# A change to a kernel

A Trainium2 kernel in Tile. Each change is traced through the code before it is run; then its result is given, and at the end why.

## The inputs

From the reference program:

~~~python
D_MODEL = 1024
BATCH = 1
SEQ = 512
DEPTH = 1
DEC_BATCH = 8
DEC_SEQ = 4
PAST_LEN = 4096
PAGE_SIZE = 128
HG_HEADS = 4
HG_DK = 128
HG_DV = 128
HG_CHUNK = 64
MLA_HEADS = 4
QK_NOPE = 128
QK_ROPE = 64
V_DIM = 128
Q_LORA = 768
KV_LORA = 256
ROPE_THETA = 10000.0
Q_BLOCK = 128
D_FF = 2816
EPS = 1e-6
HG_KW = HG_HEADS * HG_DK
HG_WIDTH = HG_HEADS * HG_DV
MLA_WIDTH = MLA_HEADS * V_DIM
MIX_WIDTH = HG_WIDTH + MLA_WIDTH
IN_SIZES = (HG_KW, HG_KW, HG_WIDTH, HG_WIDTH, Q_LORA, KV_LORA, QK_ROPE)
IN_WIDTH = sum(IN_SIZES)
IN_OFFSETS = [int(v) for v in np.cumsum(IN_SIZES)[:-1]]
N_NORMS = 6
kernel_name = "hymba_hgrn2_mla_macaron_step"
_drawn_inputs = setup_inputs
def setup_inputs(seed: int = 0) -> dict:
    key = jax.random.key(seed)
    ks = jax.random.split(key, 20)
    n_pages = PAST_LEN // PAGE_SIZE
    n_used = DEC_BATCH * n_pages
    n_pool = (5 * n_used) // 4
    nrm = lambda k, shape, s: jax.random.normal(k, shape, dtype=jnp.float32) * s
    page_table = jax.random.permutation(ks[5], n_pool)[:n_used].reshape(DEC_BATCH, n_pages).astype(jnp.int32)
    return {
        "x_prompt": nrm(ks[0], (BATCH, SEQ, D_MODEL), 1.0),
        "x_sample": nrm(ks[1], (DEC_BATCH, DEC_SEQ, D_MODEL), 1.0),
        "cache_kv_latent": nrm(ks[2], (DEPTH, n_pool, PAGE_SIZE, KV_LORA), 1.0),
        "cache_k_rope": nrm(ks[3], (DEPTH, n_pool, PAGE_SIZE, QK_ROPE), 1.0),
        "state_hgrn": nrm(ks[4], (DEPTH, DEC_BATCH, HG_HEADS, HG_DK, HG_DV), 0.5),
        "page_table": page_table,
        "hgrn_lb_logits": nrm(ks[6], (DEPTH + 1, HG_KW), 0.5),
        "norm_g": 1.0 + nrm(ks[7], (DEPTH, N_NORMS, D_MODEL), 0.1),
        "w_ffn_gate": nrm(ks[8], (DEPTH, 2, D_MODEL, D_FF), D_MODEL ** -0.5),
        "w_ffn_up": nrm(ks[9], (DEPTH, 2, D_MODEL, D_FF), D_MODEL ** -0.5),
        "w_ffn_down": nrm(ks[10], (DEPTH, 2, D_FF, D_MODEL), D_FF ** -0.5),
        "w_in": nrm(ks[11], (DEPTH, D_MODEL, IN_WIDTH), D_MODEL ** -0.5),
        "q_norm_g": 1.0 + nrm(ks[12], (DEPTH, Q_LORA), 0.1),
        "w_q_up": nrm(ks[13], (DEPTH, Q_LORA, MLA_HEADS, QK_NOPE + QK_ROPE), Q_LORA ** -0.5),
        "kv_norm_g": 1.0 + nrm(ks[14], (DEPTH, KV_LORA), 0.1),
        "w_kv_up": nrm(ks[15], (DEPTH, KV_LORA, MLA_HEADS, QK_NOPE + V_DIM), KV_LORA ** -0.5),
        "hg_norm_g": 1.0 + nrm(ks[16], (DEPTH, HG_DV), 0.1),
        "w_out": nrm(ks[17], (DEPTH, MIX_WIDTH, D_MODEL), MIX_WIDTH ** -0.5),
    }
def setup_inputs(seed=0):
    import zlib
    import numpy as np
    out = dict(_drawn_inputs(seed))
    spreads = {}
    factors = {'cache_k_rope': 3.51, 'q_norm_g': 3.498}
    for name, (base, spread) in spreads.items():
        noise = np.random.default_rng([zlib.crc32(name.encode()), seed]).standard_normal(out[name].shape)
        drawn = base * np.exp(spread * noise) if base else spread * noise
        out[name] = __import__('jax').numpy.asarray(drawn.astype(out[name].dtype))
    for name, factor in factors.items():
        out[name] = (out[name] * factor).astype(out[name].dtype)
    return out
~~~

## The kernel

This version passes the check below. Parts that the changes do not touch are left out, as marked.

~~~python
import numpy as np
from contextlib import ExitStack, contextmanager
import concourse.bass as bass
import concourse.tile as tile
from concourse import mybir
from concourse._compat import with_exitstack
F32 = mybir.dt.float32
F32R = mybir.dt.float32r
BF16 = mybir.dt.bfloat16
I32 = mybir.dt.int32
U8 = mybir.dt.uint8
AF = mybir.ActivationFunctionType
ALU = mybir.AluOpType
AX = mybir.AxisListType
P = 128
D = 1024
KD = D // P
TP = 512
NB = 8
NT = 4
TS = NB * NT
T = TP + TS
HS = (256, T - 256)
HM = max(HS)
DFF = 2816
NF = DFF // P
FCH = (((0, 8), (8, 7), (15, 7)), ((0, 6), (6, 6), (12, 5), (17, 5)))
NH = 4
R = 256
RD = 64
QL = 768
KQ = QL // P
PAST = 4096
PAGE = 128
NPG = PAST // PAGE
ROWS = 8
NBLK = PAST * NB // (P * ROWS)
EPS = 1e-6
SCALE = 1.0 / float(np.sqrt(192.0))
NEG = -1e30
STAG = 3
PTB, PEB, QNB = 2, 2, 1
QB, DRATE = 1, 0.9
KHB, CHB, STB = 2, 2, 1
NAT_D, NAT_N = 8, 8
POOL_D, POOL_M, POOL_N = 4, 4, 4
LEVELS = (64, 32, 16, 8, 4, 2, 1)
C_ID, C_COS, C_SIN, C_RST, C_CAUS, C_NEW, C_VB, C_P8 = np.cumsum([0, 128, T, T, T, 128, TS, NB]).tolist()
C_W = C_P8 + 1
V_QG, V_KVG, V_HGG, V_LB = 48, 54, 56, 57
V_N = 65
def _constants():
# ... lines 53 to 55 left out
    pos = np.concatenate([np.arange(TP), PAST + np.tile(np.arange(NT), NB)]).astype(np.float32)
# ... lines 57 to 83 left out
):
    nc = tc.nc
    sb = ctx.enter_context(tc.tile_pool(name="sb", bufs=1))
    act = ctx.enter_context(tc.tile_pool(name="act", bufs=1))
    pp = ctx.enter_context(tc.tile_pool(name="pp", bufs=1, space=bass.MemoryType.PSUM))
    dr = ctx.enter_context(tc.tile_pool(name="dr", bufs=1, space=bass.MemoryType.DRAM))
    cur = [sb]
    def table(name):
        tc.keep_in_program_order(nc.scalar.preload_act_table_set(name))
    halves = (slice(0, HS[0]), slice(HS[0], T))
    BOTH = (0, 1)
    def mk(shape, dt, tag, bufs=1, pool=None):
        return (pool or cur[-1]).tile(shape, dt, name=tag, tag=tag, bufs=bufs)
    @contextmanager
    def scope(name):
        with tc.tile_pool(name=name, bufs=1) as p_:
            cur.append(p_)
            yield p_
            cur.pop()
    def ps(name, tag="ps"):
        return pp.tile([P, 512], F32, name=name, tag=tag, bufs=4)
    def f32(ap):
        return ap.bitcast(F32)
    def actslot(name, x, dt=F32, shape=None):
        return mk(shape or [P, KD, HS[x]], dt, name + "ab"[x], pool=act)
    ident = mk([P, P], F32, "ident")
    nc.scalar.dma_start(ident, cf[:, C_ID : C_ID + P])
    h = [actslot("h", x) for x in BOTH]
    def hslices(lo, n):
        out = []
        for x in BOTH:
            o = halves[x].start
            a, b = max(lo, o), min(lo + n, halves[x].stop)
            if a < b:
                out.append((x, slice(a - o, b - o), slice(a - lo, b - lo)))
        return out
# ... lines 120 to 131 left out
    ones = mk([P, P], F32, "ones")
# ... lines 133 to 139 left out
    lb = mk([P, NH], F32, "lb")
    lb1 = mk([P, NH], F32, "lb1")
# ... lines 142 to 146 left out
    with scope("cst"):
# ... lines 148 to 162 left out
        nc.vector.tensor_scalar(out=lb1, in0=lb, scalar1=-0.5, scalar2=0.5, op0=ALU.mult, op1=ALU.add)
        nc.vector.tensor_tensor(lb, lb, lb1, op=ALU.add)
# ... lines 165 to 179 left out
        nc.gpsimd.tensor_copy(msk, mskf)
    def gcol(j):
        return gv[:, j : j + 1]
    def split(hi, lo, src):
        nc.scalar.copy(hi, src)
        nc.vector.tensor_tensor(lo, src, f32(hi), op=ALU.subtract)
    def tmp(tag, n, bufs=2, pool=sb):
        return mk([P, HM], F32, tag, bufs, pool=pool)[:, :n]
    def sumsq(srcs):
        n = srcs[0].shape[-1]
        acc = tmp("ssq", n)
        for k, s in enumerate(srcs):
            if k == 0:
                nc.scalar.activation(acc, s, AF.Square)
            else:
                q = tmp("sq1", n)
                nc.scalar.activation(q, s, AF.Square)
                nc.vector.tensor_tensor(acc, acc, q, op=ALU.add)
        return allsum(acc)
    def allsum(acc):
        pr = ps("pr")
        n = acc.shape[-1]
        nc.tensor.matmul(pr[:, :n], ones, acc, start=True, stop=True)
        return pr[:, :n]
    def rstd(out, ss, n, r=None):
        t = tmp("rs_t", out.shape[-1])
        if r is None:
            nc.scalar.activation(t, ss, AF.Ln, scale=1.0 / n, bias=epst)
            nc.scalar.activation(out, t, AF.Exp, scale=-0.5)
        else:
            nc.vector.tensor_tensor(t, r, r, op=ALU.mult)
            nc.vector.scalar_tensor_tensor(t, ss, 1.0 / n, t, op0=ALU.mult, op1=ALU.mult)
            nc.scalar.activation(t, t, AF.Ln, scale=1.0, bias=epst)
            nc.scalar.activation(t, t, AF.Exp, scale=-0.5)
            nc.vector.tensor_tensor(out, t, r, op=ALU.mult)
    def scaled_split(hi, lo, src, g):
        nc.scalar.mul(hi, src, g)
        nc.vector.scalar_tensor_tensor(lo, src, g, f32(hi), op0=ALU.mult, op1=ALU.subtract)
    def make_u(norm, x):
        h_ = actslot("uh", x, F32R)
        l_ = actslot("ul", x, F32R)
        r = tmp("rn" + "ab"[x], HS[x], 1)
        for k in range(KD):
            scaled_split(h_[:, k], l_[:, k], h[x][:, k], gcol(norm * 8 + k))
        rstd(r, sumsq([h[x][:, k] for k in range(KD)]), D)
        return h_, l_, r
    wcnt = [0, 0]
    def weight(srcs, kt, bufs=0):
        w = mk([P, 8, P], F32, "wraw", 3, pool=sb)
        if bufs:
            wh = mk([P, 8, P], F32R, "whx", bufs)
            wl = mk([P, 8, P], F32R, "wlx", bufs)
        else:
            wh = mk([P, 8, P], F32R, "wh", 2, pool=sb)
            wl = mk([P, 8, P], F32R, "wl", 2, pool=sb)
        n = P // len(srcs)
        for i, s in enumerate(srcs):
            nc.sync.dma_start(w[:, :kt, i * n : (i + 1) * n], s)
        wcnt[0] += 1
        nc.scalar.copy(wh[:, :kt], w[:, :kt])
        eng = nc.gpsimd if wcnt[1] and wcnt[0] % POOL_D < wcnt[1] else nc.vector
        eng.tensor_tensor(wl[:, :kt], w[:, :kt], f32(wh[:, :kt]), op=ALU.subtract)
        return wh, wl, kt
    def mm3(out, pairs):
        n = 0
        last = 3 * len(pairs) - 1
        for (ah, al), (bh, bl) in pairs:
            for a, b in ((ah, bh), (ah, bl), (al, bh)):
                nc.tensor.matmul(out, a, b, start=n == 0, stop=n == last)
                n += 1
    def gemm(wt, act_):
        wh, wl, kt = wt
        acc = ps("acc", "acc")
        n = act_[0].shape[-1]
        mm3(acc[:, :n], [((wh[:, k], wl[:, k]), (act_[0][:, k], act_[1][:, k])) for k in range(kt)])
        return acc[:, :n]
    def wcols(w, k0, kt, c0, n=P):
        return w[k0 * P : (k0 + kt) * P, c0 : c0 + n].rearrange("(k p) f -> p k f", p=P)
    def scale_sq(acc, mT, d, g, norm):
        q = acc if d == 0 else tmp("sq1", acc.shape[-1])
        nc.scalar.activation(q, mT[:, d], AF.Square)
        if d:
            nc.vector.tensor_tensor(acc, acc, q, op=ALU.add)
        nc.scalar.mul(mT[:, d], mT[:, d], g[:, norm * 8 + d : norm * 8 + d + 1])
    def post(x, mT, acc, r):
        s = tmp("s_post", HS[x])
        rstd(s, allsum(acc), D, r)
        for k in range(0, KD, 2):
            ks = slice(k, k + 2)
            nc.vector.tensor_tensor(mT[:, ks], mT[:, ks], s[:, None, :].broadcast_to([P, 2, HS[x]]), op=ALU.mult)
            nc.vector.tensor_tensor(h[x][:, ks], h[x][:, ks], mT[:, ks], op=ALU.add)
    def ffn(i, n_pre, n_post, xs):
        u = {x: make_u(n_pre, x) for x in xs}
        r2 = {}
        for x in xs:
            r2[x] = tmp("rh" + "ab"[x], HS[x], 1, cur[-1])
            nc.vector.tensor_scalar_mul(r2[x], u[x][2], 0.5)
        mT = {x: actslot("m", x) for x in xs}
        for c, (f0, nf) in enumerate(FCH[i]):
            hh = {x: mk([P, FCH[i][0][1], HS[x]], F32R, "hh" + "ab"[x]) for x in xs}
            hl = {x: mk([P, FCH[i][0][1], HS[x]], F32R, "hl" + "ab"[x]) for x in xs}
            for j in range(nf):
                f = f0 + j
                wg_ = weight([wcols(w_g[i], 0, KD, f * P)], KD)
                ga = {x: gemm(wg_, u[x]) for x in xs}
                wu_ = weight([wcols(w_u[i], 0, KD, f * P)], KD)
                up = {x: gemm(wu_, u[x]) for x in xs}
                for x in xs:
                    s = tmp("sil", HS[x], 3, cur[-1])
                    t = tmp("sit", HS[x], 2, cur[-1])
                    nc.vector.tensor_tensor(s, ga[x], r2[x], op=ALU.mult)
                    nc.scalar.activation(t, s, AF.Tanh)
                    nc.vector.scalar_tensor_tensor(s, t, 1.0, s, op0=ALU.add, op1=ALU.mult)
                    nc.vector.tensor_tensor(s, s, up[x], op=ALU.mult)
                    split(hh[x][:, j], hl[x][:, j], s)
                yield
            last = c == len(FCH[i]) - 1
            if last:
                table("natural_log_exp_and_others")
                sacc = {x: tmp("ssm" + "ab"[x], HS[x], 1, cur[-1]) for x in xs}
            groups = [(d,) for d in range(KD)] if not last or len(xs) == 1 else [(d,) for d in range(KD - STAG)] + [tuple(range(KD - STAG, KD))]
            for grp in groups:
                wts = {d: weight([wcols(w_d[i], f0, nf, d * P)], nf, bufs=STAG if len(grp) > 1 else 0) for d in grp}
                for x in xs:
                    for d in grp:
                        acc = gemm(wts[d], (hh[x], hl[x]))
                        if c == 0:
                            nc.scalar.copy(mT[x][:, d], acc)
                        else:
                            nc.vector.tensor_tensor(mT[x][:, d], mT[x][:, d], acc, op=ALU.add)
                        if last:
                            scale_sq(sacc[x], mT[x], d, gq, n_post)
                yield
        for x in xs:
            post(x, mT[x], sacc[x], u[x][2])
    with scope("ffn0"):
        for _ in ffn(0, 0, 1, BOTH):
            pass
    wcnt[1] = POOL_M
    U = [make_u(2, x) for x in BOTH]
    hsp = [dr.tile([P, KD, HS[x]], F32, name="hsp%d" % x, tag="hsp%d" % x) for x in BOTH]
    for x in BOTH:
        nc.sync.dma_start(hsp[x], h[x])
    oT = [actslot("m", x) for x in BOTH]
    def unspill(x):
        h[x] = actslot("h", x)
        nc.sync.dma_start(h[x], hsp[x])
    dK = ctx.enter_context(tc.tile_pool(name="dk", bufs=1))
    qsT = mk([P, 3, NB, NT, NH], F32, "qsT", pool=dK)
    kss = mk([P, 3, TS], F32, "kss", pool=dK)
    cns = mk([TS, R], F32, "cns", pool=dK)
    q2 = qsT.rearrange("p j b t h -> p j (b t h)")
    def project(x):
        unspill(x)
        oh = actslot("uh", x, F32R)
        ol = actslot("ul", x, F32R)
        for k in range(KD):
            split(oh[:, k], ol[:, k], oT[x][:, k])
        mT = actslot("m", x)
        sacc = tmp("ssp", HS[x], 1, dK)
        for d in range(KD):
            acc = gemm(weight([wcols(w_o, 0, KD, d * P)], KD), (oh, ol))
            nc.scalar.copy(mT[:, d], acc)
            scale_sq(sacc, mT, d, gv, 3)
            yield
        post(x, mT, sacc, None)
    def store(x):
        for i in range(5):
            n = P if i < 4 else TS
            for x_, src, dst in hslices(i * P, n):
                if x_ != x:
                    continue
                m = src.stop - src.start
                yt = mk([P, D], F32, "yt", 2)
                for q in range(2):
                    py = ps("py")
                    for k in range(4):
                        nc.tensor.transpose(py[:m, k * P : (k + 1) * P], h[x][:, 4 * q + k, src], ident)
                    nc.scalar.copy(yt[:m, q * 512 : (q + 1) * 512], py[:m])
                nc.sync.dma_start(y_p[i * P + dst.start : i * P + dst.stop, :] if i < 4 else y_s, yt[:m])
    with scope("mix"):
        Kh = mk([P, 3, T], F32R, "ha", pool=act)
        Kl = mk([P, 3, T], F32R, "hb", pool=act)
# ... lines 363 to 365 left out
        Cnh = mk([P, 4, R], F32R, "Cnh")
        Cnl = mk([P, 4, R], F32R, "Cnl")
        qh = [mk([P, KQ, HS[x]], F32R, "qh%d" % x) for x in BOTH]
        ql = [mk([P, KQ, HS[x]], F32R, "ql%d" % x) for x in BOTH]
        s_q = [mk([P, HS[x]], F32, "s_q%d" % x) for x in BOTH]
        def zgemm(srcs):
            w = weight(srcs, KD)
            return [gemm(w, U[x]) for x in BOTH]
        def rope(dst, src):
            sw = mk([P, T], F32, "rp_sw")
            for a in range(4):
                b = a ^ 1
                nc.scalar.copy(sw[32 * a : 32 * a + 32], src[32 * b : 32 * b + 32])
            nc.vector.tensor_tensor(sw, sw, sinT, op=ALU.mult)
            nc.vector.tensor_tensor(dst, src, cosT, op=ALU.mult)
            nc.vector.tensor_tensor(dst, dst, sw, op=ALU.add)
        with scope("kv"):
            zc = mk([P, 2, T], F32, "zc")
            s_kv = mk([P, T], F32, "s_kv")
            for j in range(2):
                a = zgemm([wcols(w_in, 0, KD, 2816 + j * P)])
                for x, hs in enumerate(halves):
                    nc.scalar.copy(zc[:, j, hs], a[x])
            a = zgemm([wcols(w_in, 0, KD, 3072, RD)] * 2)
            krz = mk([P, T], F32, "krz")
            krT = mk([P, T], F32, "krT")
            for x, hs in enumerate(halves):
                nc.vector.tensor_tensor(krz[:, hs], a[x], U[x][2], op=ALU.mult)
            ssqa = [mk([P, HS[x]], F32, "ssqq%d" % x) for x in BOTH]
            def cq(j):
                a = zgemm([wcols(w_in, 0, KD, 2048 + j * P)])
                for x in BOTH:
                    scaled_split(qh[x][:, j], ql[x][:, j], a[x], gcol(V_QG + j))
                    q = tmp("sq1", HS[x])
                    nc.scalar.activation(ssqa[x] if j == 0 else q, a[x], AF.Square)
                    if j:
                        nc.vector.tensor_tensor(ssqa[x], ssqa[x], q, op=ALU.add)
            for j in range(3):
                cq(j)
            for x, hs in enumerate(halves):
                rstd(s_kv[:, hs], sumsq([zc[:, j, hs] for j in range(2)]), R, U[x][2])
            ckT = mk([P, 2, T], F32, "ckT")
            for j in range(2):
                nc.vector.scalar_tensor_tensor(ckT[:, j], zc[:, j], gcol(V_KVG + j), s_kv, op0=ALU.mult, op1=ALU.mult)
                split(Kh[:, j], Kl[:, j], ckT[:, j])
            rope(krT, krz)
            split(Kh[:, 2], Kl[:, 2], krT)
            for j in range(3, KQ):
                cq(j)
            for x in BOTH:
                rstd(s_q[x], allsum(ssqa[x]), QL, U[x][2])
            for i in range(5):
                n = P if i < 4 else TS
                po = ps("po")
                for j, (s, m) in enumerate(((ckT[:, 0], P), (ckT[:, 1], P), (krT[0:RD], RD))):
                    nc.tensor.transpose(po[:n, j * P : j * P + m], s[:, i * P : i * P + n], ident[:m, :m])
                cn = mk([P, R + RD], F32, "cn", 2)
                nc.scalar.copy(cn[:n], po[:n, : R + RD])
                if i < 4:
                    split(Cnh[:, i], Cnl[:, i], cn[:, :R])
                else:
                    nc.vector.tensor_copy(cns, cn[:n, :R])
                dst = (ckv_p[i * P : (i + 1) * P], kr_p[i * P : (i + 1) * P]) if i < 4 else (ckv_s, kr_s)
                nc.sync.dma_start(dst[0], cn[:n, :R])
                nc.sync.dma_start(dst[1], cn[:n, R:])
            for j in range(2):
                nc.vector.tensor_copy(kss[:, j], ckT[:, j, TP:])
            nc.vector.tensor_copy(kss[0:RD, 2], krT[0:RD, TP:])
        def hgrn(hd):
            def zcol(z, off):
                a = zgemm([wcols(w_in, 0, KD, off + hd * P)])
                for x, hs in enumerate(halves):
                    nc.vector.tensor_tensor(z[:, hs], a[x], U[x][2], op=ALU.mult)
# ... lines 439 to 441 left out
            nc.scalar.activation(sg, q, AF.Tanh, scale=0.5)
            nc.vector.scalar_tensor_tensor(q, sg, 1.0, q, op0=ALU.add, op1=ALU.mult)
# ... lines 444 to 447 left out
            nc.scalar.activation(f, k, AF.Tanh, scale=0.5)
            nc.vector.tensor_scalar(out=f, in0=f, scalar1=lb1[:, hd : hd + 1], scalar2=lb[:, hd : hd + 1], op0=ALU.mult, op1=ALU.add)
            nc.vector.tensor_scalar(out=k, in0=f, scalar1=-0.5, scalar2=0.5, op0=ALU.mult, op1=ALU.add)
# ... lines 451 to 466 left out
            nc.scalar.activation(sg, gt, AF.Tanh, scale=0.5)
            nc.vector.scalar_tensor_tensor(gt, sg, 1.0, gt, op0=ALU.add, op1=ALU.mult)
            A = mk([P, 4, P], F32, "g_A")
# ... lines 470 to 472 left out
            for l, m in enumerate(LEVELS + (0,)):
                if m:
                    n = (T if m <= 2 else TP) // (2 * m)
                    E = mk([P, T], F32, "g_E", 2)
                    X = mk([P, T], F32, "g_X", 2)
                    def v4(t):
                        return t[:, : n * 2 * m].rearrange("p (n t m) -> p n t m", t=2, m=m)
# ... lines 480 to 505 left out
            nc.vector.scalar_tensor_tensor(k, k, 2.0, kd, op0=ALU.mult, op1=ALU.mult)
# ... lines 507 to 515 left out
            nc.vector.tensor_scalar_mul(q, q, 0.5)
# ... lines 517 to 520 left out
            S = None
            for c in range(4):
# ... lines 523 to 533 left out
                S = S2
# ... lines 535 to 554 left out
        with scope("hg"):
# ... lines 556 to 559 left out
            hgc = mk([P, 1], F32, "hgc")
            nc.vector.tensor_scalar_mul(hgc, gcol(V_HGG), 0.5)
            for hd in range(NH):
                hgrn(hd)
        with scope("at2"):
# ... lines 565 to 568 left out
            wkv = actslot("uh", 1, F32, [P, 2, 1024])
            nc.sync.dma_start(wkv, w_kv.rearrange("(k p) f -> p k f", p=P))
            for g in range(2):
                pu = ps("pu")
                for i in range(2):
                    for j in range(2):
                        nc.tensor.transpose(pu[:, (2 * i + j) * P : (2 * i + j + 1) * P], wkv[:, j, (2 * g + i) * 256 : (2 * g + i) * 256 + P], ident)
                split(ukh[:, 2 * g : 2 * g + 2, :], ukl[:, 2 * g : 2 * g + 2, :], pu.rearrange("p (h r) -> p h r", h=2))
            wv = wkv.rearrange("p k (h c) -> p k h c", h=NH)[:, :, :, P:]
            for j in range(2):
                split(uvh[:, j], uvl[:, j], wv[:, j])
# ... lines 580 to 582 left out
            Q = [(qh[x], ql[x]) for x in BOTH]
            with scope("rp"):
# ... lines 585 to 595 left out
            att = ExitStack()
            att.enter_context(scope("at3"))
            qlt = {}
            def prep(hd, x):
                w = weight([wq[:, :, hd, :P]], KQ)
                a = gemm(w, Q[x])
                n = HS[x]
                qn = tmp("qn", n, 1, cur[-1])
                qnh = mk([P, HM], F32R, "qnh", QNB)[:, :n]
                qnl = mk([P, HM], F32R, "qnl", QNB)[:, :n]
                nc.vector.tensor_tensor(qn, a, s_q[x], op=ALU.mult)
                split(qnh, qnl, qn)
                if hd % 2 == 0:
                    qlt[x, hd // 2] = actslot(("ul", "uh")[hd // 2], 1, F32R, [P, 2, 2, 2, n])
                qlr = qlt[x, hd // 2][:, hd % 2]
                for j in range(2):
                    a = ps("acc", "acc")
                    js = slice(j * P, (j + 1) * P)
                    mm3(a[:, :n], [((ukh[:, hd, js], ukl[:, hd, js]), (qnh, qnl))])
                    split(qlr[:, 0, j], qlr[:, 1, j], a[:, :n])
                    if x == 1:
                        nc.scalar.copy(qsT[:, j, :, :, hd], a[:, n - TS : n].rearrange("p (b t) -> p b t", b=NB))
            def soft(hd, x):
# ... lines 619 to 623 left out
                for qt in (q0, q0 + 1):
                    qs = slice(qt * P, (qt + 1) * P)
                    ls = slice((qt - q0) * P, (qt - q0 + 1) * P)
                    N = (qt + 1) * P
# ... lines 628 to 640 left out
                for qt in (q0, q0 + 1):
                    N = (qt + 1) * P
# ... lines 643 to 679 left out
            def flush():
                for g in pend:
                    next(g, None)
                pend.clear()
            def attend(hd, x, mid=None):
                sv = soft(hd, x)
                if mid:
                    mid()
                flush()
                v = value(hd, x, sv)
                next(v)
                pend.append(v)
# ... lines 692 to 697 left out
            for hd in range(NH):
                attend(hd, 1, (lambda: prep(hd + 2, 1)) if hd < 2 else None)
                for _ in range(2):
                    next(pj, None)
            flush()
            for _ in pj:
                pass
            att.close()
    with scope("dec"):
# ... lines 707 to 713 left out
        def decode_prep():
            for j in range(10):
                for g in range(4):
                    src = q2[(j % 4) * 32 : (j % 4) * 32 + 32, j // 4]
                    if g % 2:
                        nc.scalar.copy(qrep[g * 32 : g * 32 + 32, j], src)
                    else:
                        nc.vector.tensor_copy(qrep[g * 32 : g * 32 + 32, j], src)
# ... lines 722 to 750 left out
        slots = ("uhb", "ulb", "hb")
        def decode():
            for b in range(NB):
# ... lines 754 to 758 left out
                for i in range(2):
# ... lines 760 to 814 left out
                    for c in range(16):
                        if c % 2 == 0:
                            ch = mk([P, 2, R], F32R, "ch", CHB)
                            cl = mk([P, 2, R], F32R, "cl", CHB)
# ... lines 819 to 856 left out
        wcnt[1] = POOL_N
        decode_prep()
        decode_new()
        ga, gb = decode(), ffn(1, 4, 5, (0,))
# ... lines 861 to 869 left out
        for _ in ga:
            pass
        decode_end()
        gp = project(1)
        while gp or gb:
            if gb and next(gb, gb) is gb:
                gb = None
            if gp and next(gp, gp) is gp:
                gp = None
    wcnt[1] = 0
    with scope("fin"):
        store(0)
        for _ in ffn(1, 4, 5, (1,)):
            pass
        store(1)
_OUTS = [
# ... lines 886 to 911 left out
def kernel(**inputs):
# ... lines 913 to 917 left out
    args = [nc.dram_tensor(n, a.shape, mybir.dt.from_np(a.dtype), kind="ExternalInput").ap() for n, a in arrays.items()]
    for i, (shape, _) in enumerate(_OUTS):
        args.append(nc.dram_tensor(f"out_{i}", shape, F32, kind="ExternalOutput").ap())
# ... lines 921 to 925 left out
~~~

## The check

Each version is built for the chip and then run in the instruction-level simulator with its race detector on. The run must end, and the outputs must be finite and agree with the reference within bounds. A version can fail by a data race, a semaphore race, a deadlock, NaN or inf, wrong values, a read of memory that it has not written, or a refusal by the build. The simulator fills memory that was never written with NaN and refuses most reads of bytes that still belong to an earlier tile. Tile gives a tile its slot at its first write; tiles of one tag take their slots in the order in which the code first writes them, while other ready work may be reordered; a deadlock over slots is found when the kernel is built. The race detector takes semaphore waits and drains, with what follows from them, as order. Queue order serves between TensorE's matmuls and transposes, except in the row-tile case below; on another engine it does not order a compute instruction's write after an earlier compute instruction's read, whatever the distance. It also counts as data races, when nothing orders them, two engines on one PSUM bank and 32-partition quadrant, reads included; two matmuls from different row tiles of one tiling mode into one bank and quadrant; and two Pool instructions in which different Q7 cores both read or both write the same 16 partitions, the cores being counted from each operand's start partition. A wait on an engine's compute instruction covers its earlier compute instructions. Most reads of SBUF or PSUM bytes last written under another tensor's name are refused, padding included.

## Change 1, to the kernel above

~~~diff
--- before.py
+++ after.py
@@ -38,12 +38,18 @@
 EPS = 1e-6
 SCALE = 1.0 / float(np.sqrt(192.0))
 NEG = -1e30
-STAG = 3
+STAG = 4
+PJ, PJU = ((0, 0, 0, 0), (2, 2, 2, 9)), 0
+NPS, PRT = {"ps": 4, "acc": 4, "pr": 1}, "ps"
+USQ, PPOOL = (), 2
+JOBS = (0, 1, 2, 6, 7, 8, 3, 4, 5)
+CQ, NST = (0, 0, 0, 0, 3), 3
+FILL = (3, (6,), 8)
 PTB, PEB, QNB = 2, 2, 1
-QB, DRATE = 1, 0.9
-KHB, CHB, STB = 2, 2, 1
+QB, DRATE = 1, 0.8
+KHB, STB = 2, 1
 NAT_D, NAT_N = 8, 8
-POOL_D, POOL_M, POOL_N = 4, 4, 4
+POOL_D, POOL_M, POOL_N, POOL_E, POOL_F = 4, 4, 4, 0, 4
 LEVELS = (64, 32, 16, 8, 4, 2, 1)
 C_ID, C_COS, C_SIN, C_RST, C_CAUS, C_NEW, C_VB, C_P8 = np.cumsum([0, 128, T, T, T, 128, TS, NB]).tolist()
 C_W = C_P8 + 1
@@ -88,20 +94,19 @@
     pp = ctx.enter_context(tc.tile_pool(name="pp", bufs=1, space=bass.MemoryType.PSUM))
     dr = ctx.enter_context(tc.tile_pool(name="dr", bufs=1, space=bass.MemoryType.DRAM))
     cur = [sb]
-    def table(name):
-        tc.keep_in_program_order(nc.scalar.preload_act_table_set(name))
+    nc.scalar.preload_act_table_set("natural_log_exp_and_others")
     halves = (slice(0, HS[0]), slice(HS[0], T))
     BOTH = (0, 1)
     def mk(shape, dt, tag, bufs=1, pool=None):
         return (pool or cur[-1]).tile(shape, dt, name=tag, tag=tag, bufs=bufs)
     @contextmanager
     def scope(name):
-        with tc.tile_pool(name=name, bufs=1) as p_:
+        with tc.tile_pool(name=name, bufs=1, reuse_waits="tile") as p_:
             cur.append(p_)
             yield p_
             cur.pop()
     def ps(name, tag="ps"):
-        return pp.tile([P, 512], F32, name=name, tag=tag, bufs=4)
+        return pp.tile([P, 512], F32, name=name, tag=tag, bufs=NPS[tag])
     def f32(ap):
         return ap.bitcast(F32)
     def actslot(name, x, dt=F32, shape=None):
@@ -160,8 +165,7 @@
         nc.vector.tensor_tensor(lbm, lbe[:, :NH], lbe[:, NH:], op=ALU.add)
         nc.vector.reciprocal(lbm, lbm)
         nc.vector.tensor_tensor(lb, lbe[:, :NH], lbm, op=ALU.mult)
-        nc.vector.tensor_scalar(out=lb1, in0=lb, scalar1=-0.5, scalar2=0.5, op0=ALU.mult, op1=ALU.add)
-        nc.vector.tensor_tensor(lb, lb, lb1, op=ALU.add)
+        nc.vector.tensor_scalar(out=lb1, in0=lb, scalar1=-1.0, scalar2=1.0, op0=ALU.mult, op1=ALU.add)
         pt_sb = mk([P, NBLK], I32, "pt_sb")
         nc.scalar.dma_start(pt_sb, ptl)
         p8 = mk([P, 1], F32, "p8")
@@ -185,7 +189,15 @@
         nc.vector.tensor_tensor(lo, src, f32(hi), op=ALU.subtract)
     def tmp(tag, n, bufs=2, pool=sb):
         return mk([P, HM], F32, tag, bufs, pool=pool)[:, :n]
-    def sumsq(srcs):
+    def sumsq_pe(srcs):
+        n = srcs[0].shape[-1]
+        pr = ps("pr", PRT)
+        for k, s in enumerate(srcs):
+            q = tmp("sq1", n)
+            nc.scalar.activation(q, s, AF.Square)
+            nc.tensor.matmul(pr[:, :n], ones, q, start=k == 0, stop=k == len(srcs) - 1)
+        return pr[:, :n]
+    def sumsq(srcs, eng=None):
         n = srcs[0].shape[-1]
         acc = tmp("ssq", n)
         for k, s in enumerate(srcs):
@@ -194,10 +206,10 @@
             else:
                 q = tmp("sq1", n)
                 nc.scalar.activation(q, s, AF.Square)
-                nc.vector.tensor_tensor(acc, acc, q, op=ALU.add)
+                (eng or nc.vector).tensor_tensor(acc, acc, q, op=ALU.add)
         return allsum(acc)
     def allsum(acc):
-        pr = ps("pr")
+        pr = ps("pr", PRT)
         n = acc.shape[-1]
         nc.tensor.matmul(pr[:, :n], ones, acc, start=True, stop=True)
         return pr[:, :n]
@@ -221,14 +233,14 @@
         r = tmp("rn" + "ab"[x], HS[x], 1)
         for k in range(KD):
             scaled_split(h_[:, k], l_[:, k], h[x][:, k], gcol(norm * 8 + k))
-        rstd(r, sumsq([h[x][:, k] for k in range(KD)]), D)
+        rstd(r, (sumsq_pe if norm in USQ else sumsq)([h[x][:, k] for k in range(KD)]), D)
         return h_, l_, r
     wcnt = [0, 0]
     def weight(srcs, kt, bufs=0):
         w = mk([P, 8, P], F32, "wraw", 3, pool=sb)
         if bufs:
-            wh = mk([P, 8, P], F32R, "whx", bufs)
-            wl = mk([P, 8, P], F32R, "wlx", bufs)
+            wh = mk([P, 8, P], F32R, "whx", STAG, pool=st)
+            wl = mk([P, 8, P], F32R, "wlx", STAG, pool=st)
         else:
             wh = mk([P, 8, P], F32R, "wh", 2, pool=sb)
             wl = mk([P, 8, P], F32R, "wl", 2, pool=sb)
@@ -264,20 +276,29 @@
     def post(x, mT, acc, r):
         s = tmp("s_post", HS[x])
         rstd(s, allsum(acc), D, r)
+        yield
         for k in range(0, KD, 2):
             ks = slice(k, k + 2)
-            nc.vector.tensor_tensor(mT[:, ks], mT[:, ks], s[:, None, :].broadcast_to([P, 2, HS[x]]), op=ALU.mult)
-            nc.vector.tensor_tensor(h[x][:, ks], h[x][:, ks], mT[:, ks], op=ALU.add)
-    def ffn(i, n_pre, n_post, xs):
-        u = {x: make_u(n_pre, x) for x in xs}
+            eng = nc.gpsimd if KD - k <= PPOOL else nc.vector
+            eng.tensor_tensor(mT[:, ks], mT[:, ks], s[:, None, :].broadcast_to([P, 2, HS[x]]), op=ALU.mult)
+            eng.tensor_tensor(h[x][:, ks], h[x][:, ks], mT[:, ks], op=ALU.add)
+    def sigmoid(out, z):
+        nc.scalar.activation(out, z, AF.Exp, scale=-1.0)
+        nc.scalar.activation(out, out, AF.Ln, bias=ones[:, :1])
+        nc.scalar.activation(out, out, AF.Exp, scale=-1.0)
+    def ffn(i, n_pre, n_post, xs, after=None, pre=None):
+        pool = cur[-1]
+        yield
+        u = pre or {x: make_u(n_pre, x) for x in xs}
         r2 = {}
         for x in xs:
-            r2[x] = tmp("rh" + "ab"[x], HS[x], 1, cur[-1])
-            nc.vector.tensor_scalar_mul(r2[x], u[x][2], 0.5)
+            r2[x] = u[x][2]
+        yield
         mT = {x: actslot("m", x) for x in xs}
+        ends = []
         for c, (f0, nf) in enumerate(FCH[i]):
-            hh = {x: mk([P, FCH[i][0][1], HS[x]], F32R, "hh" + "ab"[x]) for x in xs}
-            hl = {x: mk([P, FCH[i][0][1], HS[x]], F32R, "hl" + "ab"[x]) for x in xs}
+            hh = {x: mk([P, FCH[i][0][1], HS[x]], F32R, "hh" + "ab"[x], pool=pool) for x in xs}
+            hl = {x: mk([P, FCH[i][0][1], HS[x]], F32R, "hl" + "ab"[x], pool=pool) for x in xs}
             for j in range(nf):
                 f = f0 + j
                 wg_ = weight([wcols(w_g[i], 0, KD, f * P)], KD)
@@ -285,21 +306,20 @@
                 wu_ = weight([wcols(w_u[i], 0, KD, f * P)], KD)
                 up = {x: gemm(wu_, u[x]) for x in xs}
                 for x in xs:
-                    s = tmp("sil", HS[x], 3, cur[-1])
-                    t = tmp("sit", HS[x], 2, cur[-1])
+                    s = tmp("sil", HS[x], 3, pool)
+                    t = tmp("sit", HS[x], 2, pool)
                     nc.vector.tensor_tensor(s, ga[x], r2[x], op=ALU.mult)
-                    nc.scalar.activation(t, s, AF.Tanh)
-                    nc.vector.scalar_tensor_tensor(s, t, 1.0, s, op0=ALU.add, op1=ALU.mult)
+                    sigmoid(t, s)
+                    nc.vector.tensor_tensor(s, s, t, op=ALU.mult)
                     nc.vector.tensor_tensor(s, s, up[x], op=ALU.mult)
                     split(hh[x][:, j], hl[x][:, j], s)
                 yield
             last = c == len(FCH[i]) - 1
             if last:
-                table("natural_log_exp_and_others")
-                sacc = {x: tmp("ssm" + "ab"[x], HS[x], 1, cur[-1]) for x in xs}
+                sacc = {x: tmp("ssm" + "ab"[x], HS[x], 1, pool) for x in xs}
             groups = [(d,) for d in range(KD)] if not last or len(xs) == 1 else [(d,) for d in range(KD - STAG)] + [tuple(range(KD - STAG, KD))]
             for grp in groups:
-                wts = {d: weight([wcols(w_d[i], f0, nf, d * P)], nf, bufs=STAG if len(grp) > 1 else 0) for d in grp}
+                wts = {d: weight([wcols(w_d[i], f0, nf, d * P)], nf, bufs=len(grp) > 1) for d in grp}
                 for x in xs:
                     for d in grp:
                         acc = gemm(wts[d], (hh[x], hl[x]))
@@ -309,20 +329,28 @@
                             nc.vector.tensor_tensor(mT[x][:, d], mT[x][:, d], acc, op=ALU.add)
                         if last:
                             scale_sq(sacc[x], mT[x], d, gq, n_post)
+                    if last and grp is groups[-1]:
+                        ends.append((x, post(x, mT[x], sacc[x], u[x][2])))
+                        next(ends[-1][1])
                 yield
-        for x in xs:
-            post(x, mT[x], sacc[x], u[x][2])
+        for x, p in ends:
+            next(p, None)
+            if after:
+                after(x)
+    stg = ExitStack()
+    st = stg.enter_context(tc.tile_pool(name="st", bufs=1, side="right", reuse_waits="tile"))
     with scope("ffn0"):
-        for _ in ffn(0, 0, 1, BOTH):
+        U = [None, None]
+        hsp = [dr.tile([P, KD, HS[x]], F32, name="hsp%d" % x, tag="hsp%d" % x) for x in BOTH]
+        def pre_mix(x):
+            nc.sync.dma_start(hsp[x], h[x])
+            U[x] = make_u(2, x)
+        for _ in ffn(0, 0, 1, BOTH, pre_mix):
             pass
     wcnt[1] = POOL_M
-    U = [make_u(2, x) for x in BOTH]
-    hsp = [dr.tile([P, KD, HS[x]], F32, name="hsp%d" % x, tag="hsp%d" % x) for x in BOTH]
-    for x in BOTH:
-        nc.sync.dma_start(hsp[x], h[x])
     oT = [actslot("m", x) for x in BOTH]
     def unspill(x):
-        h[x] = actslot("h", x)
+        h[x] = mk([P, KD, HS[x]], F32, ("q0", "hb")[x], pool=act)
         nc.sync.dma_start(h[x], hsp[x])
     dK = ctx.enter_context(tc.tile_pool(name="dk", bufs=1))
     qsT = mk([P, 3, NB, NT, NH], F32, "qsT", pool=dK)
@@ -335,6 +363,7 @@
         ol = actslot("ul", x, F32R)
         for k in range(KD):
             split(oh[:, k], ol[:, k], oT[x][:, k])
+        yield
         mT = actslot("m", x)
         sacc = tmp("ssp", HS[x], 1, dK)
         for d in range(KD):
@@ -342,7 +371,7 @@
             nc.scalar.copy(mT[:, d], acc)
             scale_sq(sacc, mT, d, gv, 3)
             yield
-        post(x, mT, sacc, None)
+        yield from post(x, mT, sacc, None)
     def store(x):
         for i in range(5):
             n = P if i < 4 else TS
@@ -359,18 +388,46 @@
                 nc.sync.dma_start(y_p[i * P + dst.start : i * P + dst.stop, :] if i < 4 else y_s, yt[:m])
     with scope("mix"):
         Kh = mk([P, 3, T], F32R, "ha", pool=act)
-        Kl = mk([P, 3, T], F32R, "hb", pool=act)
+        zkv = mk([P, 3, T], F32, "hb", pool=act)
+        zc, krz = zkv[:, :2], zkv[:, 2]
         trig = mk([P, 2, T], F32, "trig")
         nc.scalar.dma_start(trig, cf[:, C_COS : C_COS + 2 * T].rearrange("p (i t) -> p i t", i=2))
         cosT, sinT = trig[:, 0], trig[:, 1]
         Cnh = mk([P, 4, R], F32R, "Cnh")
         Cnl = mk([P, 4, R], F32R, "Cnl")
-        qh = [mk([P, KQ, HS[x]], F32R, "qh%d" % x) for x in BOTH]
-        ql = [mk([P, KQ, HS[x]], F32R, "ql%d" % x) for x in BOTH]
+        q0 = mk([P, 2, KQ, HS[0]], F32R, "q0", pool=act)
+        q1 = mk([P, 2, KQ, HS[1]], F32R, "q1")
+        qh, ql = (q0[:, 0], q1[:, 0]), (q0[:, 1], q1[:, 1])
         s_q = [mk([P, HS[x]], F32, "s_q%d" % x) for x in BOTH]
         def zgemm(srcs):
             w = weight(srcs, KD)
             return [gemm(w, U[x]) for x in BOTH]
+        def cq(j, a, x):
+            scaled_split(qh[x][:, j], ql[x][:, j], a, gcol(V_QG + j))
+            q = tmp("sq1", HS[x])
+            nc.scalar.activation(s_q[x] if j == 0 else q, a, AF.Square)
+            if j:
+                nc.vector.tensor_tensor(s_q[x], s_q[x], q, op=ALU.add)
+        def kvz(j, a, x):
+            nc.scalar.copy(zkv[:, j, halves[x]], a)
+        def job(i):
+            if i < KQ:
+                return [wcols(w_in, 0, KD, 2048 + i * P)], cq, i
+            i -= KQ
+            if i < 2:
+                return [wcols(w_in, 0, KD, 2816 + i * P)], kvz, i
+            return [wcols(w_in, 0, KD, 3072, RD)] * 2, kvz, i
+        jobs = iter(JOBS)
+        def more(n):
+            for i in [i for _, i in zip(range(n), jobs)]:
+                srcs, ev, j = job(i)
+                for x, a in enumerate(zgemm(srcs)):
+                    ev(j, a, x)
+        first = [(weight(srcs, KD, True), ev, j) for srcs, ev, j in (job(next(jobs)) for _ in range(NST))]
+        for x in BOTH:
+            for w, ev, j in first:
+                ev(j, gemm(w, U[x]), x)
+        stg.close()
         def rope(dst, src):
             sw = mk([P, T], F32, "rp_sw")
             for a in range(4):
@@ -379,58 +436,6 @@
             nc.vector.tensor_tensor(sw, sw, sinT, op=ALU.mult)
             nc.vector.tensor_tensor(dst, src, cosT, op=ALU.mult)
             nc.vector.tensor_tensor(dst, dst, sw, op=ALU.add)
-        with scope("kv"):
-            zc = mk([P, 2, T], F32, "zc")
-            s_kv = mk([P, T], F32, "s_kv")
-            for j in range(2):
-                a = zgemm([wcols(w_in, 0, KD, 2816 + j * P)])
-                for x, hs in enumerate(halves):
-                    nc.scalar.copy(zc[:, j, hs], a[x])
-            a = zgemm([wcols(w_in, 0, KD, 3072, RD)] * 2)
-            krz = mk([P, T], F32, "krz")
-            krT = mk([P, T], F32, "krT")
-            for x, hs in enumerate(halves):
-                nc.vector.tensor_tensor(krz[:, hs], a[x], U[x][2], op=ALU.mult)
-            ssqa = [mk([P, HS[x]], F32, "ssqq%d" % x) for x in BOTH]
-            def cq(j):
-                a = zgemm([wcols(w_in, 0, KD, 2048 + j * P)])
-                for x in BOTH:
-                    scaled_split(qh[x][:, j], ql[x][:, j], a[x], gcol(V_QG + j))
-                    q = tmp("sq1", HS[x])
-                    nc.scalar.activation(ssqa[x] if j == 0 else q, a[x], AF.Square)
-                    if j:
-                        nc.vector.tensor_tensor(ssqa[x], ssqa[x], q, op=ALU.add)
-            for j in range(3):
-                cq(j)
-            for x, hs in enumerate(halves):
-                rstd(s_kv[:, hs], sumsq([zc[:, j, hs] for j in range(2)]), R, U[x][2])
-            ckT = mk([P, 2, T], F32, "ckT")
-            for j in range(2):
-                nc.vector.scalar_tensor_tensor(ckT[:, j], zc[:, j], gcol(V_KVG + j), s_kv, op0=ALU.mult, op1=ALU.mult)
-                split(Kh[:, j], Kl[:, j], ckT[:, j])
-            rope(krT, krz)
-            split(Kh[:, 2], Kl[:, 2], krT)
-            for j in range(3, KQ):
-                cq(j)
-            for x in BOTH:
-                rstd(s_q[x], allsum(ssqa[x]), QL, U[x][2])
-            for i in range(5):
-                n = P if i < 4 else TS
-                po = ps("po")
-                for j, (s, m) in enumerate(((ckT[:, 0], P), (ckT[:, 1], P), (krT[0:RD], RD))):
-                    nc.tensor.transpose(po[:n, j * P : j * P + m], s[:, i * P : i * P + n], ident[:m, :m])
-                cn = mk([P, R + RD], F32, "cn", 2)
-                nc.scalar.copy(cn[:n], po[:n, : R + RD])
-                if i < 4:
-                    split(Cnh[:, i], Cnl[:, i], cn[:, :R])
-                else:
-                    nc.vector.tensor_copy(cns, cn[:n, :R])
-                dst = (ckv_p[i * P : (i + 1) * P], kr_p[i * P : (i + 1) * P]) if i < 4 else (ckv_s, kr_s)
-                nc.sync.dma_start(dst[0], cn[:n, :R])
-                nc.sync.dma_start(dst[1], cn[:n, R:])
-            for j in range(2):
-                nc.vector.tensor_copy(kss[:, j], ckT[:, j, TP:])
-            nc.vector.tensor_copy(kss[0:RD, 2], krT[0:RD, TP:])
         def hgrn(hd):
             def zcol(z, off):
                 a = zgemm([wcols(w_in, 0, KD, off + hd * P)])
@@ -439,15 +444,15 @@
             q = mk([P, T], F32, "g_q", 2)
             sg = mk([P, T], F32, "g_sg")
             zcol(q, 0)
-            nc.scalar.activation(sg, q, AF.Tanh, scale=0.5)
-            nc.vector.scalar_tensor_tensor(q, sg, 1.0, q, op0=ALU.add, op1=ALU.mult)
+            sigmoid(sg, q)
+            nc.vector.tensor_tensor(q, q, sg, op=ALU.mult)
             f = mk([P, T], F32, "g_f", 2)
             k = mk([P, T], F32, "g_k", 2)
             b = mk([P, T], F32, "g_b")
             zcol(k, 512)
-            nc.scalar.activation(f, k, AF.Tanh, scale=0.5)
+            sigmoid(f, k)
             nc.vector.tensor_scalar(out=f, in0=f, scalar1=lb1[:, hd : hd + 1], scalar2=lb[:, hd : hd + 1], op0=ALU.mult, op1=ALU.add)
-            nc.vector.tensor_scalar(out=k, in0=f, scalar1=-0.5, scalar2=0.5, op0=ALU.mult, op1=ALU.add)
+            nc.vector.tensor_scalar(out=k, in0=f, scalar1=-1.0, scalar2=1.0, op0=ALU.mult, op1=ALU.add)
             nc.scalar.activation(f, f, AF.Ln)
             nc.vector.tensor_tensor_scan(b, rst, f, 0.0, op0=ALU.mult, op1=ALU.add)
             v = mk([P, T], F32, "g_f", 2)
@@ -464,8 +469,8 @@
             gt = mk([P, T], F32, "g_g")
             zcol(gt, 1536)
             sg = mk([P, T], F32, "g_sg")
-            nc.scalar.activation(sg, gt, AF.Tanh, scale=0.5)
-            nc.vector.scalar_tensor_tensor(gt, sg, 1.0, gt, op0=ALU.add, op1=ALU.mult)
+            sigmoid(sg, gt)
+            nc.vector.tensor_tensor(gt, gt, sg, op=ALU.mult)
             A = mk([P, 4, P], F32, "g_A")
             As = mk([TS, TS], F32, "g_As")
             nc.gpsimd.memset(A, 0.0)
@@ -503,7 +508,7 @@
                 bv = b[:, lo : lo + n * m].rearrange("p (n m) -> p n m", m=m)
                 nc.vector.tensor_tensor(kd[:, lo : lo + n * m].rearrange("p (n m) -> p n m", m=m), bv[:, :, m - 1 : m].broadcast_to([P, n, m]), bv, op=ALU.subtract)
             nc.scalar.activation(kd, kd, AF.Exp)
-            nc.vector.scalar_tensor_tensor(k, k, 2.0, kd, op0=ALU.mult, op1=ALU.mult)
+            nc.vector.tensor_tensor(k, k, kd, op=ALU.mult)
             kn = mk([P, 4, P], F32, "g_kn")
             tp = ps("tp")
             for c in range(4):
@@ -513,7 +518,6 @@
             nc.tensor.transpose(tp[:TS, :P], k[:, TP:], ident)
             ks = mk([TS, P], F32, "g_ks")
             nc.scalar.copy(ks, tp[:TS, :P])
-            nc.vector.tensor_scalar_mul(q, q, 0.5)
             S0 = mk([P, NB, P], F32, "g_S0")
             nc.sync.dma_start(S0, state[:, hd].rearrange("b k v -> k b v"))
             ob = mk([P, T], F32, "g_o")
@@ -557,31 +561,48 @@
             nc.scalar.dma_start(rst, cf[:, C_RST : C_RST + T])
             vblk = mk([TS, NB], F32, "vblk")
             nc.scalar.dma_start(vblk, cf[:TS, C_VB : C_VB + NB])
-            hgc = mk([P, 1], F32, "hgc")
-            nc.vector.tensor_scalar_mul(hgc, gcol(V_HGG), 0.5)
+            hgc = gcol(V_HGG)
             for hd in range(NH):
                 hgrn(hd)
+                more(CQ[hd])
         with scope("at2"):
             uvr = mk([P, 2, 2, NH, P], F32R, "uvr")
             uvh, uvl = uvr[:, 0], uvr[:, 1]
             ukr = mk([P, 2, NH, R], F32R, "ukr")
             ukh, ukl = ukr[:, 0], ukr[:, 1]
-            wkv = actslot("uh", 1, F32, [P, 2, 1024])
-            nc.sync.dma_start(wkv, w_kv.rearrange("(k p) f -> p k f", p=P))
-            for g in range(2):
-                pu = ps("pu")
-                for i in range(2):
-                    for j in range(2):
-                        nc.tensor.transpose(pu[:, (2 * i + j) * P : (2 * i + j + 1) * P], wkv[:, j, (2 * g + i) * 256 : (2 * g + i) * 256 + P], ident)
-                split(ukh[:, 2 * g : 2 * g + 2, :], ukl[:, 2 * g : 2 * g + 2, :], pu.rearrange("p (h r) -> p h r", h=2))
-            wv = wkv.rearrange("p k (h c) -> p k h c", h=NH)[:, :, :, P:]
-            for j in range(2):
-                split(uvh[:, j], uvl[:, j], wv[:, j])
             qrh = mk([P, 2, T], F32R, "qrh")
             qrl = mk([P, 2, T], F32R, "qrl")
             wq = w_q.rearrange("(k p) (h c) -> p k h c", p=P, c=192)
             Q = [(qh[x], ql[x]) for x in BOTH]
-            with scope("rp"):
+            with scope("kv"):
+                wkv = mk([P, 2, 1024], F32, "wkv")
+                nc.sync.dma_start(wkv, w_kv.rearrange("(k p) f -> p k f", p=P))
+                more(CQ[4])
+                s_kv = mk([P, T], F32, "s_kv")
+                krT = mk([P, T], F32, "krT")
+                for x, hs in enumerate(halves):
+                    nc.vector.tensor_tensor(krz[:, hs], krz[:, hs], U[x][2], op=ALU.mult)
+                for x, hs in enumerate(halves):
+                    rstd(s_kv[:, hs], sumsq([zc[:, j, hs] for j in range(2)]), R, U[x][2])
+                rope(krT, krz)
+                ckT = mk([P, 2, T], F32, "ckT")
+                for j in range(2):
+                    nc.vector.scalar_tensor_tensor(ckT[:, j], zc[:, j], gcol(V_KVG + j), s_kv, op0=ALU.mult, op1=ALU.mult)
+                Kl = mk([P, 3, T], F32R, "hb", pool=act)
+                for j in range(3):
+                    split(Kh[:, j], Kl[:, j], ckT[:, j] if j < 2 else krT)
+                for g in range(2):
+                    pu = ps("pu")
+                    for i in range(2):
+                        for j in range(2):
+                            nc.tensor.transpose(pu[:, (2 * i + j) * P : (2 * i + j + 1) * P], wkv[:, j, (2 * g + i) * 256 : (2 * g + i) * 256 + P], ident)
+                    split(ukh[:, 2 * g : 2 * g + 2, :], ukl[:, 2 * g : 2 * g + 2, :], pu.rearrange("p (h r) -> p h r", h=2))
+                wv = wkv.rearrange("p k (h c) -> p k h c", h=NH)[:, :, :, P:]
+                for j in range(2):
+                    split(uvh[:, j], uvl[:, j], wv[:, j])
+                more(9)
+                for x in BOTH:
+                    rstd(s_q[x], allsum(s_q[x]), QL, U[x][2])
                 for g in range(2):
                     w = weight([wq[:, :, 2 * g + i, P:] for i in range(2)], KQ)
                     a = [gemm(w, Q[x]) for x in BOTH]
@@ -593,6 +614,24 @@
                     split(qrh[:, g], qrl[:, g], qr)
                     for i in range(2):
                         nc.scalar.copy(qsT[0:RD, 2, :, :, 2 * g + i], qr[i * RD : (i + 1) * RD, TP:].rearrange("p (b t) -> p b t", b=NB))
+                cna = mk([P, 5, R + RD], F32, "uha", pool=act)
+                for i in range(5):
+                    n = P if i < 4 else TS
+                    po = ps("po")
+                    for j, (s, m) in enumerate(((ckT[:, 0], P), (ckT[:, 1], P), (krT[0:RD], RD))):
+                        nc.tensor.transpose(po[:n, j * P : j * P + m], s[:, i * P : i * P + n], ident[:m, :m])
+                    cn = cna[:, i]
+                    nc.scalar.copy(cn[:n], po[:n, : R + RD])
+                    if i < 4:
+                        split(Cnh[:, i], Cnl[:, i], cn[:, :R])
+                    else:
+                        nc.vector.tensor_copy(cns, cn[:n, :R])
+                    dst = (ckv_p[i * P : (i + 1) * P], kr_p[i * P : (i + 1) * P]) if i < 4 else (ckv_s, kr_s)
+                    nc.sync.dma_start(dst[0], cn[:n, :R])
+                    nc.sync.dma_start(dst[1], cn[:n, R:])
+                for j in range(2):
+                    nc.vector.tensor_copy(kss[:, j], ckT[:, j, TP:])
+                nc.vector.tensor_copy(kss[0:RD, 2], krT[0:RD, TP:])
             att = ExitStack()
             att.enter_context(scope("at3"))
             qlt = {}
@@ -695,14 +734,29 @@
                 attend(hd, 0, (lambda: prep(hd - 2, 1)) if hd >= 2 else None)
             flush()
             pj = project(0)
+            next(pj)
+            def mid(hd):
+                if hd < 2:
+                    prep(hd + 2, 1)
+                for _ in range(PJ[0][hd]):
+                    next(pj, None)
             for hd in range(NH):
-                attend(hd, 1, (lambda: prep(hd + 2, 1)) if hd < 2 else None)
-                for _ in range(2):
+                attend(hd, 1, lambda: mid(hd))
+                for _ in range(PJ[1][hd]):
                     next(pj, None)
+            if PJU:
+                u4 = make_u(4, 0)
             flush()
-            for _ in pj:
-                pass
+            if not PJU:
+                u4 = make_u(4, 0)
             att.close()
+    def start(g):
+        next(g)
+        return g
+    ffa = ExitStack()
+    ffa.enter_context(scope("ffa"))
+    gb = ffn(1, 4, 5, (0,), pre={0: u4})
+    next(gb)
     with scope("dec"):
         o3 = mk([P, 3, 2, P], F32, "o3")
         L3 = mk([P, 3, P], F32, "L3")
@@ -711,6 +765,8 @@
         for q in qbd:
             nc.gpsimd.memset(f32(q), 0.0)
         qrep = mk([P, 10, P], F32, "qrep")
+        cbs = mk([P, 2, 2, 2, R], F32R, "cbs"), mk([P, 2, 2, 2, R], F32R, "hb", pool=act)
+        cbuf = [cbs[i % 2][:, i // 2] for i in range(4)]
         def decode_prep():
             for j in range(10):
                 for g in range(4):
@@ -748,7 +804,7 @@
             for j in range(2):
                 nc.tensor.matmul(o[:, j * P : (j + 1) * P], cns[:, j * P : (j + 1) * P], pnT, start=True, stop=True)
             nc.vector.tensor_copy(o3[:, 2], o.rearrange("p (j q) -> p j q", j=4)[:, :2])
-        slots = ("uhb", "ulb", "hb")
+        slots = ("uhb", "ulb", "ha")
         def decode():
             for b in range(NB):
                 q = qbd[b % QB]
@@ -814,8 +870,7 @@
                     o = ps("o")
                     for c in range(16):
                         if c % 2 == 0:
-                            ch = mk([P, 2, R], F32R, "ch", CHB)
-                            cl = mk([P, 2, R], F32R, "cl", CHB)
+                            ch, cl = (cbuf[(c // 2) % 4][:, i] for i in range(2))
                             split(ch, cl, craws[c // 8][:, c % 8 : c % 8 + 2])
                         last = c == 15
                         nc.tensor.matmul(o[:32, :R], pq[:, c], ch[:, c % 2], start=c == 0, stop=False, skip_group_check=True)
@@ -857,7 +912,7 @@
         wcnt[1] = POOL_N
         decode_prep()
         decode_new()
-        ga, gb = decode(), ffn(1, 4, 5, (0,))
+        ga = decode()
         na, nb = 4 * 16, int((22 + 32) * DRATE)
         ia = ib = 0
         while ia < na:
@@ -870,18 +925,32 @@
         for _ in ga:
             pass
         decode_end()
+    wcnt[1] = POOL_E
+    def tail_a():
+        yield from gb
+        store(0)
+    with scope("fin"):
+        gB = ffn(1, 4, 5, (1,))
+        next(gB)
+        ta = tail_a()
+        def fill(n):
+            for _ in range(n):
+                next(ta, None)
         gp = project(1)
-        while gp or gb:
-            if gb and next(gb, gb) is gb:
-                gb = None
-            if gp and next(gp, gp) is gp:
-                gp = None
-    wcnt[1] = 0
-    with scope("fin"):
-        store(0)
-        for _ in ffn(1, 4, 5, (1,)):
+        next(gp)
+        fill(FILL[0])
+        for d, _ in enumerate(gp):
+            fill(d in FILL[1])
+        next(gB)
+        wcnt[1] = POOL_F
+        fill(FILL[2])
+        wcnt[1] = POOL_E
+        for _ in ta:
+            pass
+        for _ in gB:
             pass
         store(1)
+    ffa.close()
 _OUTS = [
     ((TP, D), (1, TP, D)), ((TS, D), (NB, NT, D)),
     ((TP, R), (1, 1, TP, R)), ((TP, RD), (1, 1, TP, RD)), ((NH, P, P), (1, 1, NH, P, P)),
~~~

### Trace

1. Hunks, in order.
 - Constants: `STAG` 3 to 4, `NPS`, `JOBS`, `CQ`, `NST`, `FILL`, `DRATE`; `CHB` goes.
 - One early `preload_act_table_set`; `scope` gets `reuse_waits="tile"`; PSUM counts come from `NPS`.
 - `lb1` becomes 1-lb; the sigmoid is built from Exp/Ln/Exp.
 - Staged weights `whx`/`wlx` move to pool `st` on the right side.
 - `post` becomes a generator, its last pair on GpSimd; `ffn` gains `after` and `pre`.
 - The spill and `make_u(2, x)` move into `pre_mix`; `unspill` uses tags `q0` and `hb`.
 - The kv work moves from before `hgrn` to `at2`: `zkv` and later `Kl` in `hb`, `q0` in act, `cna` in `uha`.
 - Decode: craws in `uhb`, `ulb`, `ha`; `cbuf` in `cbs` and `hb`.
 - The end interleaves `project(1)`, `gb`, `store(0)` and `gB`.

2. PSUM. `NPS` gives 4 banks to `ps` and 4 to `acc`; `PRT` is `"ps"`, so the `pr` entry is never allocated. That is 8 banks, all there are. In `ffn0` one step holds `ga` for two halves and `up` for two, 4 `acc` tiles, before the evacuations. In `first` each `gemm` is evacuated by `ev` before the next. No hold exceeds 4.

3. Is the arithmetic preserved? Old FFN: s = z/2, (tanh(z/2)+1)*s = z*sig(z). New: `r2[x] = u[x][2]`, s = z, `sigmoid(t, s)`, s*t. Same. In `hgrn` the old q was doubled and k halved, so products agreed; later q was halved and k doubled. The new q and k are unscaled and both corrections are removed. f was tanh*0.5(1-lb)+0.5(1+lb); it is now sig*(1-lb)+lb. The gate was doubled with `hgc` halved; both are undone. Lines inside `hgrn` are left out, but each printed scale has its partner.

4. Can the sigmoid make inf? Exp(-z) overflows only for z below about -88; projections of normed rows by D**-0.5 weights are of order one. `bias=ones[:, :1]` is a [128,1] operand; `ones` already feeds `allsum`. Near sig = 1, a table error of about 1e-5 makes k slightly negative, which is harmless since Ln is taken of f.

5. Are staged weights alive when used? `st` is entered before `ffn0` and closed after `first`. `ffn0` takes groups 0,1,2,3 and (4,5,6,7): 4 `whx`, 4 bufs. Then `first` takes 3. `wraw` has 3 bufs, freed after each split, so the fourth load waits only on an earlier split. Later FFNs have one half, so `len(grp) > 1` is false and `st` is not touched after `close`.

6. Space in `ffn0`. act: four pairs of 8192+9216 = 69632, plus `q0` 2*6*256*4 = 12288, 81920. Visible sb: weights 28672, ten tmp 11520, ident and ones 1024, about 41.2K bytes. `ffn0`: hh/hl 34816, sil/sit 5760, ssm 2304, 42880. `st` 8*4096 = 32768. The sum is near 199K bytes of about 212,800; the rest is small printed vectors and unseen constants. The 12288 of `q0` leaves `mix` and enters act, so `hg` and attention do not grow by it. In `dec` `q0` stays held, but ch/cl's 8192 becomes `cbs`'s 8192; the full `dec` total cannot be formed.

7. `post` as generator. In `ffn0`'s last group, x=0 does its gemms, then `next(ends[-1][1])` computes s; x=1 likewise. `s_post` has 2 bufs. Then `next(p, None)` finishes x=0, and `after(0)` spills and calls `make_u(2, 0)`, overwriting `rna`, last read in post's first part and the last `ga` product. Closed. GpSimd gets k=6 only: SBUF operands starting at partition 0, so each core stays on its own partitions.

8. Job iterator. `zip(range(n), jobs)` draws from the range first, so an exhausted range takes no job. `first` takes 0,1,2; `more(0)` four times; `more(3)` takes 6,7,8 (kvz 0,1,2); `more(9)` takes 3,4,5. `s_q` starts at job 0 and adds jobs 1..5, then `allsum(s_q[x])` reads it before `rstd` overwrites it. All of zkv is written before `krz` and `zc` are read.

9. Tag `hb`: h[1], `zkv`, `Kl`, `cbs[1]`, h[1] again. Does `Kl` wait on a read that comes later? `rope(krT, krz)` and both `ckT` products are coded before the split into `Kl`. `sumsq` of `zc` is earlier still. No cycle. `cbs[1]` is first written in decode, after attention's reads of `Kl`; `unspill(1)` comes after `decode_end`.

10. Tags `uha`, `ha`, `q0`. U[0] is last read in `more(9)`; `cna` is written after that, [P,5,320] = 6400 of 8192 bytes. `oh` of project(0) follows its DMAs, then `u4`. `q0` holds Q[0], read by the rope gemms in scope `kv` and `prep(hd, 0)`; `project(0)` begins after the x=0 attention and later `prep` calls use x=1.

11. Does `project(0)` finish before `make_u(4, 0)`? After the opening `next(pj)`, trips give 2+2+2 = d0..d5; the final 9 give d6, d7, post's first half, its second half and the end. oT[0] is split before mT takes `ma`, after `flush()`.

12. `cbuf`: index (c//2)%4 picks `cbs[k%2][:, k//2]`, [P,2,2,R], and `[:, i]` gives [P,2,R]. c=0,2,4,6 use four pairs, c=8 returns to the first; Tile orders the rewrite after the matmul reads. Other decode lines are left out.

13. The end. `next(gB)` only stores pool `fin`. `next(gp)` splits oT[1]; the loop gets eight d yields plus post's, then ends with h[1] updated; the second `next(gB)` then makes u. `tail_a` drains `gb`, whose post ends before `store(0)` reads h[0]. `next(ta, None)` tolerates exhaustion. `ffa` closes after `fin`, last in first out. No slot is held across an order that reverses.

14. Weighing. No fault follows from the printed lines. The riskiest new access is `Kl` taking over `zkv`'s bytes in `hb`; it is closed by `ckT` and `rope` being coded before `split(Kh[:, j], Kl[:, j], ...)`. What remains open is the space in `dec`. The forecast is a pass.

Verdict before the run: it passes the check (chance of passing: 80 in 100).

### Result

The version passed the check.

## Why change 1 passed

A near version deadlocked:

~~~text
DeadlockException: Deadlock detected!
Tile whx_4667 (needed by I-4670, InstTensorCopy from kernel.py::241) is waiting for a slot of tag 'whx' (without tag= or offset=, a tile's tag is its name) of pool 'st' (bufs=4); all of that tag's slots are held by whx_4643, whx_4649, whx_4655, whx_4661.
Tile q0_7933 (needed by I-7934, InstDMACopy from kernel.py::341) is waiting for a slot of tag 'q0' (without tag= or offset=, a tile's tag is its name) of pool 'act' (bufs=1); all of that tag's slots are held by q0_4638.
[cut]
~~~

From that version to this one (the hunks that bear on the fault; 14 others are left out):

~~~diff
--- before.py
+++ after.py
@@ -40,12 +40,15 @@
 NEG = -1e30
 STAG = 4
+PJ, PJU = ((0, 0, 0, 0), (2, 2, 2, 9)), 0
+NPS, PRT = {"ps": 4, "acc": 4, "pr": 1}, "ps"
+USQ, PPOOL = (), 2
 JOBS = (0, 1, 2, 6, 7, 8, 3, 4, 5)
-CQ, NST = (0, 0, 0, 0, 2), 5
-FILL = (3, 0, 8)
+CQ, NST = (0, 0, 0, 0, 3), 3
+FILL = (3, (6,), 8)
 PTB, PEB, QNB = 2, 2, 1
 QB, DRATE = 1, 0.8
 KHB, STB = 2, 1
 NAT_D, NAT_N = 8, 8
-POOL_D, POOL_M, POOL_N, POOL_E = 4, 4, 4, 0
+POOL_D, POOL_M, POOL_N, POOL_E, POOL_F = 4, 4, 4, 0, 4
 LEVELS = (64, 32, 16, 8, 4, 2, 1)
 C_ID, C_COS, C_SIN, C_RST, C_CAUS, C_NEW, C_VB, C_P8 = np.cumsum([0, 128, T, T, T, 128, TS, NB]).tolist()
~~~

The easiest break is the staging in `first`. The list comprehension calls `weight(srcs, KD, True)` `NST` times before any `gemm`, and each call takes a `whx` slot from pool `st`, which has `STAG = 4`. Now `NST` is 3, so all three fit.

The near version had `NST` 5 with the same 4 slots. Its message shows `whx_4667` waiting at the `InstTensorCopy` while the four earlier `whx` tiles hold every slot.

The cycle follows from the stated rule that a tag's tiles are first written in code order. Each staged weight is read by its x=0 `gemm` and again by its x=1 `gemm`. The x=1 pass comes after the x=0 product of the fifth weight, and all those products take `acc` tiles. So the first weight cannot be released until the fifth has been multiplied, and the fifth needs that release. This chain through `acc` is likely; the message names the `whx` wait and its four holders.

The second line, `q0_7933` behind `q0_4638`, is likely the consequence: `unspill(0)` waits for readers of `q0` that come after the stuck work.

`ffn0` stages exactly `STAG` weights, so it fits too. The job total still closes: 3 + 3 + 3 against 5 + 2 + 2. Tile found the near deadlock while building, so nothing reached a chip.

The trace in hindsight. The forecast was right. Step 5 decided it: 4 `whx` tiles for 4 slots in `ffn0`, then 3 in `first`. It did not spell out that `first` would lock with more than 4, and step 14 ranked `Kl` in `hb` as the riskier access.

One wording is false. Step 10 says "U[0] is last read in `more(9)`", but `rstd(s_q[x], allsum(s_q[x]), QL, U[x][2])` reads `U[0][2]` afterwards. That is tag `rna`, so the `uha` conclusion stands.

The byte sums in step 6 recount correctly, to 198784. The pass settles the open `dec` space, which the trace could not total. Step 3 leaned on left-out `hgrn` lines, step 12 on left-out `decode` lines, and step 4 on a guess about input size.

To carry over. When a change stages several weights before looping over halves, compare the number staged with the tag's slots: if every weight is read again in the second half, and the products of both halves take tiles of one tag, all of them must fit at once.
